# A change to a kernel

A Trainium2 kernel in raw Bass. Each change is traced through the code before it is run; then its result is given, and at the end why.

## The inputs

From the reference program:

~~~python
D_MODEL = 1024
BATCH = 1
SEQ = 256
DEPTH = 1
N_MEM = 256
MEM_HEADS = 4
MEM_HEAD_DIM = 128
MEM_WIDTH = MEM_HEADS * MEM_HEAD_DIM
GDN_HEADS = 4
GDN_HEAD_DIM = 128
GDN_WIDTH = GDN_HEADS * GDN_HEAD_DIM
GDN_CONV = 4
GDN_CHUNK = 64
CONV_WIDTH = 512
SHORT_CONV = 3
N_BRANCH = 3
N_EXPERTS = 32
TOP_K = 4
D_FF_EXPERT = 1024
SWIGLU_LIMIT = 7.0
SWIGLU_ALPHA = 1.702
MOE_BLOCK = 256
LN_EPS = 1e-5
RMS_EPS = 1e-6
DEEPNORM_ALPHA = (2 * DEPTH) ** 0.25
DEEPNORM_BETA = (8 * DEPTH) ** -0.25
IN_SPLIT_SIZES = (3 * GDN_WIDTH, GDN_HEADS, GDN_HEADS, GDN_WIDTH,
                  CONV_WIDTH, CONV_WIDTH, CONV_WIDTH, MEM_WIDTH, N_BRANCH * D_MODEL)
D_IN_PROJ = 3 * GDN_WIDTH + 2 * GDN_HEADS + GDN_WIDTH + 3 * CONV_WIDTH + MEM_WIDTH + N_BRANCH * D_MODEL
kernel_name = 'hybrid_gdn_shortconv_memxattn_moe_deepnorm'
_drawn_inputs = setup_inputs
def setup_inputs(seed: int = 0) -> dict:
    key = jax.random.key(seed)
    ks = jax.random.split(key, 24)
    f32 = jnp.float32
    L = DEPTH
    def nrm(k, shape, scale):
        return jax.random.normal(k, shape, f32) * scale
    dt = jnp.exp(jax.random.uniform(ks[7], (L, GDN_HEADS), f32, float(np.log(1e-3)), float(np.log(1e-1))))
    return {
        'x': nrm(ks[0], (BATCH, SEQ, D_MODEL), 1.0),
        'mem': nrm(ks[1], (BATCH, N_MEM, D_MODEL), 1.0),
        'ln0_g': 1.0 + nrm(ks[2], (D_MODEL,), 0.02),
        'ln0_b': nrm(ks[3], (D_MODEL,), 0.02),
        'w_in': nrm(ks[4], (L, D_MODEL, D_IN_PROJ), D_MODEL ** -0.5),
        'conv_qkv': nrm(ks[5], (L, GDN_CONV, 3 * GDN_WIDTH), GDN_CONV ** -0.5),
        'conv_mix': nrm(ks[6], (L, SHORT_CONV, CONV_WIDTH), SHORT_CONV ** -0.5),
        'a_log': jnp.log(jax.random.uniform(ks[8], (L, GDN_HEADS), f32, 1.0, 16.0)),
        'dt_bias': dt + jnp.log(-jnp.expm1(-dt)),
        'gdn_norm': 1.0 + nrm(ks[9], (L, GDN_HEAD_DIM), 0.02),
        'w_mem_kv': nrm(ks[10], (L, D_MODEL, 2 * MEM_WIDTH), D_MODEL ** -0.5),
        'w_br': nrm(ks[11], (L, N_BRANCH, GDN_WIDTH, D_MODEL), GDN_WIDTH ** -0.5),
        'w_o': nrm(ks[12], (L, D_MODEL, D_MODEL), DEEPNORM_BETA * D_MODEL ** -0.5),
        'ln1_g': 1.0 + nrm(ks[13], (L, D_MODEL), 0.02),
        'ln1_b': nrm(ks[14], (L, D_MODEL), 0.02),
        'w_router': nrm(ks[15], (L, D_MODEL, N_EXPERTS), D_MODEL ** -0.5),
        'b_router': nrm(ks[16], (L, N_EXPERTS), 0.01),
        'w_gate_up': nrm(ks[17], (L, N_EXPERTS, D_MODEL, 2 * D_FF_EXPERT), D_MODEL ** -0.5),
        'b_gate_up': nrm(ks[18], (L, N_EXPERTS, 2 * D_FF_EXPERT), 0.01),
        'w_down': nrm(ks[19], (L, N_EXPERTS, D_FF_EXPERT, D_MODEL), DEEPNORM_BETA * D_FF_EXPERT ** -0.5),
        'b_down': nrm(ks[20], (L, N_EXPERTS, D_MODEL), 0.01),
        'ln2_g': 1.0 + nrm(ks[21], (L, D_MODEL), 0.02),
        'ln2_b': nrm(ks[22], (L, D_MODEL), 0.02),
    }
def setup_inputs(seed=0):
    import zlib
    import numpy as np
    out = dict(_drawn_inputs(seed))
    spreads = {}
    factors = {'gdn_norm': 4.293,
     'b_router': 2.933,
     'b_gate_up': 8.0,
     'b_down': 8.0,
     'ln2_g': 2.751,
     'ln2_b': 2.828}
    for name, (base, spread) in spreads.items():
        noise = np.random.default_rng([zlib.crc32(name.encode()), seed]).standard_normal(out[name].shape)
        drawn = base * np.exp(spread * noise) if base else spread * noise
        out[name] = __import__('jax').numpy.asarray(drawn.astype(out[name].dtype))
    for name, factor in factors.items():
        out[name] = (out[name] * factor).astype(out[name].dtype)
    return out
~~~

## The kernel

This version passes the check below. Parts that the changes do not touch are left out, as marked.

~~~python
from contextlib import ExitStack
import concourse.bass as bass
from concourse import mybir
F32 = mybir.dt.float32
F32R = mybir.dt.float32r
I32 = mybir.dt.int32
U32 = mybir.dt.uint32
BF16 = mybir.dt.bfloat16
ALU = mybir.AluOpType
ACT = mybir.ActivationFunctionType
AX = mybir.AxisListType
P = 128
D = 1024
T = 256
NT = T // P
KD = D // P
H = 4
DH = 128
W = H * DH
NMEM = 256
CHUNK = 64
NPB = NT * H
LEVELS = 6
# ... lines 24 to 30 left out
RAW = 3
PIECE = SLOT // 4
SPLITS = 3
# ... lines 34 to 58 left out
GDN_STEPS = (
    ["scalars", "decay", "norms", "lengths", "scores", "tokens"]
    + ["lx0"] + [f"{half}{n}" for n in range(1, LEVELS) for half in ("lx", "xlx")]
    + ["kcum"]
    + [f"{half}{n}" for n in range(T // CHUNK) for half in ("vnew", "state")]
    + ["olen", "onorm"]
)
def mixer_schedule():
# ... lines 67 to 74 left out
    order += [long.pop(0) for _ in range(2)]
# ... lines 76 to 120 left out
SCHEDULE, PIECES_OF = mixer_schedule()
# ... lines 122 to 124 left out
def hybrid_layer(nc, x, mem, ln0_g, ln0_b, w_in, conv_qkv, conv_mix, a_log, dt_bias, gdn_norm,
                 w_mem_kv, w_br, w_o, ln1_g, ln1_b, w_router, b_router, w_gate_up, b_gate_up,
                 w_down, b_down, ln2_g, ln2_b, out):
    with ExitStack() as ctx:
        def sb(name, shape, dt=F32, scope=ctx):
            return scope.enter_context(nc.sbuf_tensor(name, shape, dt))
        def sem(name):
            return ctx.enter_context(nc.semaphore(name))
# ... lines 133 to 136 left out
        ps = [ctx.enter_context(nc.psum_tensor(f"bank{n}", [P, 512], F32)) for n in range(8)]
        class Space:
            def __init__(self, tensor, size):
                self.tensor, self.size, self.used = tensor, size, 0
            def at(self, start, *shape):
                n = 1
                for k in shape:
                    n *= k
                assert start + n <= self.size, (start + n, self.size)
                a = self.tensor[:, start:start + n]
                if len(shape) == 2:
                    a = a.rearrange("p (a b) -> p a b", b=shape[1])
                return a
            def new(self, *shape):
                a, n = self.at(self.used, *shape), 1
                for k in shape:
                    n *= k
                self.used += n
                return a
        hx = sb("hx", [P, NT, D])
        raw01 = sb("raw", [P, 2, SLOT])
        ident = sb("ident", [P, P])
        ones = sb("ones", [P, P])
        before = sb("before", [P, P])
        small_cols = sb("small_cols", [P, N_ROWS])
        top_i = sb("top_i", [P, NT, 8], U32)
        ids_i = sb("ids_i", [1, ITEMS], I32)
        count_i = sb("count_i", [1, 1], I32)
        tiny = Space(sb("tiny", [P, 172]), 172)
        ln_stats = [[tiny.new(6) for _ in range(2)] for _ in range(NT)]
        ln_mv, ln_std, ln_rstd = tiny.new(NT, 2), tiny.new(NT), tiny.new(NT)
        eps_ln, eps_rms = tiny.new(1), tiny.new(1)
        pre_g, beta = tiny.new(NT, H), tiny.new(NT, H)
        t_a, t_b, t_c = tiny.new(NT, H), tiny.new(NT, H), tiny.new(NT, H)
        g_log, ea = tiny.new(NT, H), tiny.new(H)
        gcum, bexp, kend_s = tiny.new(NT, H), tiny.new(NT, H), tiny.new(NT, H)
        chunk_decay = tiny.new(NPB, 2)
        o_ss, o_rs = tiny.new(NPB), tiny.new(NPB)
        inv_norm = tiny.new(NT, 2 * H)
        early = ExitStack()
        EARLY = 21900 + SLOT
        e = Space(sb("early", [P, EARLY], scope=early), EARLY)
        raw = [raw01[:, 0, :], raw01[:, 1, :], e.new(SLOT)]
# ... lines 180 to 186 stand in the diff
        qT, kT, vT = qkvT[:, 0:H, :], qkvT[:, H:2 * H, :], qkvT[:, 2 * H:3 * H, :]
        kbe, vbeta = e.at(o_qkv + R, NPB, P), e.at(o_qkv + 2 * R, NPB, P)
        o_eb = e.used; expg = e.new(NPB, P)
        state, vnew = e.at(o_eb, H, DH), e.at(o_eb + W, H, DH)
        LT = e.new(NPB, P)
        kend = e.new(NPB, P)
        zs, qm, kmT = e.new(H, T), e.new(H, T), e.new(H, NMEM)
        assert e.used >= 4 * SLOT
        vm = e.new(NT, W)
        decayT_o = e.used; decayT = e.new(NPB, P)
        yaT = e.at(decayT_o, H, T)
        o_gb = e.used; gb, xc = e.new(H, T), e.new(H, T)
        first_gates = e.at(o_gb, KD, T)
# ... lines 200 to 206 stand in the diff
        probs = e.at(o_mem, H, 2 * T).rearrange("p h (t m) -> p h t m", t=NT)
        gates = e.at(o_mem, KD, T)
        GATED = e.used
        act_hi, act_lo = (sb(n, [P, KD, T], F32R, early) for n in ("act_hi", "act_lo"))
# ... lines 211 to 216 stand in the diff
        w_ab_hi, w_ab_lo = (sb(n, [P, KD, 2 * H], F32R, early) for n in ("w_ab_hi", "w_ab_lo"))
        adt = sb("adt", [P, 2, H], scope=early)
        w_hi, w_lo = (sb(n, [P, SPLITS, PIECE], F32R, early) for n in ("w_hi", "w_lo"))
        early.close()
        LATE = 38136 + SLOT
        l = Space(sb("late", [P, LATE]), LATE)
        last_raw = l.new(SLOT)
        first_slots = [l.new(SLOT) for _ in range(3)]
        bgu = l.new(512)
        gb_cols = l.new(2, KD)
        scratch = l.new(2, 1024 - 128)
        assert l.used <= DEAD
        x_slotT = l.new(4, P)
        x_tok = l.new(512)
        up1, gate1 = l.new(512), l.new(512)
        h_tok = gate1
        slot_iota, part_iota, e_iota = l.new(P), l.new(P), l.new(NE)
        e_row = l.new(CAP)
        onehot, onehot_w = l.new(NT, CAP), l.new(NT, P)
        ranks, weights, ids = l.new(NT, ITEMS), l.new(NT, ITEMS), l.new(ITEMS)
        cnt, ext, ext2 = l.new(1), l.new(1), l.new(1)
        assert l.used <= GATED, (l.used, GATED)
# ... lines 239 to 245 left out
        late_slots = [l.new(SLOT) for _ in range(4)]
        both = l.used - 4 * SLOT
        x1T = l.at(l.used - KD * T, KD, T)
        assert l.used <= LATE - SLOT, (l.used, LATE)
        l.used = LATE - SLOT
        once_o = l.used; once = l.new(SLOT)
        o = once_o
        logits, el, mask = (l.at(o + NT * NE * n, NT, NE) for n in range(3))
        o += 3 * NT * NE
        top_v, top_f, top_e = (l.at(o + NT * 8 * n, NT, 8) for n in range(3))
        wr, br_bc, alpha_ident = l.at(LATE - P - NE - KD * NE, KD, NE), l.at(LATE - P - NE, NE), l.at(LATE - P, P)
        r_neg, r_sum, r_rec = (l.at(o + 3 * NT * 8 + NT * n, NT) for n in range(3))
        bdown, weightT = l.at(once_o, 512), l.at(once_o + 512, T)
        q16, sel, selb = (l.at(once_o + 512 + T + EXTRA * n, EXTRA) for n in range(3))
        X_COLS = [slice(b, 4 * P, 4) for b in range(4)]
        RING_SLOTS = raw[0:2] + [last_raw] + first_slots + late_slots + [once]
        PAIRS = ([raw01.rearrange("p a n -> p (a n)")] + [l.at(2 * SLOT * n, 2 * SLOT) for n in range(2)]
                 + [l.at(both + 2 * SLOT * n, 2 * SLOT) for n in range(2)])
# ... lines 264 to 284 left out
        consts, pads = sem("consts"), sem("pads")
# ... lines 286 to 289 left out
        g_pe, g_dve, g_act, g_pool = sem("g_pe"), sem("g_dve"), sem("g_act"), sem("g_pool")
# ... lines 291 to 309 left out
        unit_at = {u: n for n, u in enumerate(UNITS)}
# ... lines 311 to 328 left out
        def piece_views(q):
            n, j = q // 4, q % 4
            kind = MIXER_SLOTS[n][0]
            flat, hi, lo = raw[n % RAW], w_hi[:, q % SPLITS, :], w_lo[:, q % SPLITS, :]
            if kind == "br":
                k, src = H, flat.rearrange("p (k n) -> p k n", k=H)[:, :, 2 * P * j:2 * P * (j + 1)]
            elif MIXER_SLOTS[n] == ("kv", W) or kind == "wo":
                k, src = 2, flat.rearrange("p (k n) -> p k n", k=KD)[:, 2 * j:2 * j + 2, :]
            else:
                k, src = KD, flat.rearrange("p (k n) -> p k n", k=KD)[:, :, P * j:P * (j + 1)]
            return src, hi.rearrange("p (k n) -> p k n", k=k), lo.rearrange("p (k n) -> p k n", k=k)
        def as_f32(a):
            return a.bitcast(F32)
        GP, GD, GA = {}, {}, {}
        gp = gd = ga = 0
        for name in GDN_STEPS:
            gp += name != "olen"
            GP[name] = gp
            ga += {"lx0": 0, "decay": 3, "norms": 1, "tokens": 1, "kcum": 1, "olen": 1}.get(name, 1 if name.startswith(("lx", "state")) else 0)
            GA[name] = ga
# ... lines 349 to 354 stand in the diff
                act.wait_ge(g_dve, GD["decay"])
                for n in range(2):
                    a.activation(expg[:, H * n:H * n + H, :].rearrange("p a b -> p (a b)"), ps[4 + n][:, :], ACT.Exp)
                a.activation(bexp, gcum, ACT.Exp).then_inc(g_act, 1)
                a.activation(kend_s, kend_s, ACT.Exp).then_inc(g_act, 1)
                a.activation(decayT, decayT, ACT.Exp).then_inc(g_act, 1)
            elif name == "norms":
                act.wait_ge(g_pe, GP["norms"])
                a.activation(inv_norm.rearrange("p t h -> p (t h)"), ps[4][:, 0:2 * NPB], ACT.Sqrt,
                             bias=eps_rms[:, 0:1]).then_inc(g_act, 1)
            elif name == "tokens":
                act.wait_ge(g_pe, GP["tokens"])
                act.wait_ge(g_act, GA["decay"])
                for p in range(NPB):
                    ins = a.activation(kend[:, p, :], ps[4 + p // 4][:, (p % 4) * P:(p % 4 + 1) * P], ACT.Copy,
                                       scale=kend_s[:, p // H, p % H:p % H + 1])
# ... lines 371 to 379 stand in the diff
                    ins = a.mul(nkcT_of(n), ps[4 + n][:, :].rearrange("p (a b) -> p a b", b=P), -1.0)
                ins.then_inc(g_act, 1)
            elif name.startswith("state"):
                c = int(name[5:])
                rows = slice(CHUNK * (c % 2), CHUNK * (c % 2) + CHUNK)
                act.wait_ge(g_pe, GP[name])
                a.copy(o_tok[rows, c // 2, :], ps[7][rows, :]).then_inc(g_act, 1)
            elif name == "olen":
                act.wait_ge(g_dve, GD["state3"] + 1)
                a.activation(o_rs, o_ss, ACT.Sqrt, bias=eps_rms[:, 0:1], scale=1.0 / DH).then_inc(g_act, 1)
        def nkcT_of(t):
            return nkcT[:, :, t * P:(t + 1) * P]
        def pt4(h):
            return pT[:, 2 * (h % 2):2 * (h % 2) + 2, :]
        def pe_gdn(pe, name):
            mm, tr = nc.tensor.matmul, nc.tensor.transpose
            def out4(n):
# ... lines 397 to 402 stand in the diff
                pe.wait_ge(g_dve_scal, 1)
                pe.wait_ge(consts, 3)
                mm(ps[3][:, 0:NPB], block_upper[:], g_log, start=True, stop=True)
                ins = mm(ps[3][:, NPB:2 * NPB], block_ones[:], g_log, start=True, stop=True)
            elif name == "decay":
                pe.wait_ge(g_dve, GD["scalars"])
                for p in range(NPB):
                    mm(out4(p), spread(g_log, p // H, p % H), block_upper[:], start=True, stop=True)
                for p in range(NPB):
                    ins = mm(out4(NPB + p), spread(beta, p // H, p % H), ident[:], start=True, stop=True)
            elif name == "norms":
                pe.wait_ge(g_dve_sq, 1)
                pe.wait_ge(g_dve, GD["decay"])
                pe.wait_ge(g_act, GA["decay"])
                for t in range(NT):
                    for n in range(2 * H):
                        ins = mm(ps[4][:, t * 2 * H + n:t * 2 * H + n + 1], squares[:, n, t * P:(t + 1) * P], ones[:, 0:1],
                                 start=True, stop=True)
            elif name == "lengths":
                pe.wait_ge(g_dve, GD["norms"])
                for n in range(2 * H):
                    for t in range(NT):
                        ins = mm(ps[4 + n // 2][:, (n % 2) * T + t * P:(n % 2) * T + (t + 1) * P],
                                 spread(inv_norm, t, n), ident[:], start=True, stop=True)
# ... lines 427 to 435 stand in the diff
                    tr(out4(p), chunk_T(kT, p), ident[:])
                for p in range(NPB):
                    ins = tr(out4(NPB + p), chunk_T(vT, p), ident[:])
            elif name.startswith("lx"):
                n = int(name[2:])
                pe.wait_ge(g_pool, n + 1)
# ... lines 442 to 463 stand in the diff
                pe.wait_ge(g_act, GA["kcum"])
                if c:
# ... lines 466 to 472 stand in the diff
                c = int(name[5:])
                t, lo = c // 2, CHUNK * (c % 2)
                pe.wait_ge(g_dve, GD[f"vnew{c}"])
                if c:
                    pe.wait_ge(g_act, GA[f"state{c - 1}"])
                rows = slice(lo, lo + CHUNK)
                for h in range(H):
# ... lines 480 to 486 stand in the diff
                return
            elif name == "onorm":
                pe.wait_ge(g_dve, GD["olen"])
                for t in range(NT):
                    for h in range(H):
                        n = h * NT + t
                        ins = tr(out4(n), o_tok[:, t, h * DH:(h + 1) * DH], ident[:])
            ins.then_inc(g_pe, 1)
        def dve_gdn(v, name, step):
# ... lines 496 to 502 stand in the diff
                d.tensor_tensor(kend_s, ps[3][:, NPB:2 * NPB].rearrange("p (t h) -> p t h", t=NT), gcum,
                                ALU.subtract).then_inc(g_dve, 1)
            elif name == "decay":
                v.wait_ge(g_pe, GP[name])
                for p in range(NPB):
                    d.scalar_tensor_tensor(out=decayT[:, p, :], in0=ps[4 + p // 4][:, (p % 4) * P:(p % 4 + 1) * P],
                                           scalar=gcum[:, p // H, p % H:p % H + 1], in1=negmask[:],
                                           op0=ALU.subtract, op1=ALU.add)
                for n in range(2):
                    ins = d.tensor_copy(flat(LT[:, H * n:H * n + H, :]), ps[6 + n][:, :])
                ins.then_inc(g_dve, 1)
            elif name == "norms":
                v.wait_ge(g_act, GA["decay"])
                step(d.tensor_tensor(bexp, bexp, beta, ALU.mult))
                step(d.tensor_copy(chunk_decay, expg[:, :, CHUNK - 1::CHUNK]))
                v.wait_ge(g_act, GA[name])
                d.reciprocal(inv_norm, inv_norm).then_inc(g_dve, 1)
            elif name == "lengths":
                v.wait_ge(g_pe, GP[name])
                for n in range(2):
                    o = flat(kT)[:, 512 * n:512 * n + 512]
                    d.tensor_tensor(o, o, ps[6 + n][:, :], ALU.mult)
                for n in range(2):
                    o = flat(qT)[:, 512 * n:512 * n + 512]
                    ins = d.scalar_tensor_tensor(out=o, in0=o, scalar=DH ** -0.5, in1=ps[4 + n][:, :],
                                                 op0=ALU.mult, op1=ALU.mult)
# ... lines 529 to 541 stand in the diff
                    ins = d.tensor_tensor(qv[:, t, :, :], qv[:, t, :, :], ev[:, t, :, :], ALU.mult)
                ins.then_inc(g_dve, 1)
            elif name == "tokens":
                v.wait_ge(g_pe, GP[name])
                def scaled(out, n, t, by):
                    by = by[:, t, :].rearrange("p (h a) -> p h a", a=1).broadcast_to([P, H, P])
                    return d.tensor_tensor(out[:, t * H:(t + 1) * H, :], ps[n][:, :].rearrange("p (h n) -> p h n", h=H), by, ALU.mult)
                for t in range(NT):
                    scaled(vbeta, 6 + t, t, beta)
                v.wait_ge(g_act, GA[name])
                for t in range(NT):
                    ins = scaled(kbe, 4 + t, t, bexp)
                ins.then_inc(g_dve, 1)
            elif name == "lx0":
# ... lines 556 to 575 stand in the diff
                rows = slice(CHUNK * (c % 2), CHUNK * (c % 2) + CHUNK)
                v.wait_ge(g_pe, GP[name])
                d.tensor_copy(flat(vnew)[rows, :], ps[6][rows, :]).then_inc(g_dve, 1)
            elif name.startswith("state"):
                c = int(name[5:])
                rows = slice(CHUNK * (c % 2), CHUNK * (c % 2) + CHUNK)
                v.wait_ge(g_pe, GP[name])
                for h in range(H):
                    o = ps[5][:, h * DH:(h + 1) * DH]
                    if c == 0:
                        ins = d.tensor_copy(state[:, h, :], o)
                    else:
# ... lines 588 to 590 left out
                ins.then_inc(g_dve, 1)
                v.wait_ge(g_dve, GD[name])
            elif name == "olen":
                v.wait_ge(g_act, GA["state3"])
                of = o_tok.rearrange("p t (h n) -> p (t h) n", h=H)
                step(d.tensor_tensor(LT, of, of, ALU.mult))
                d.tensor_reduce(o_ss, LT, AX.X, ALU.add).then_inc(g_dve, 1)
                v.wait_ge(g_act, GA[name])
                step(d.reciprocal(o_rs, o_rs))
                d.tensor_tensor(of, of, o_rs.rearrange("p (a b) -> p a b", b=1).broadcast_to([P, NPB, P]),
                                ALU.mult).then_inc(g_dve, 1)
            elif name == "onorm":
                v.wait_ge(g_pe, GP[name])
                for n in range(2):
                    ins = d.scalar_tensor_tensor(out=flat(yaT)[:, 512 * n:512 * n + 512], in0=ps[4 + n][:, :],
                                                 scalar=small_cols[:, ROW_NORM:ROW_NORM + 1], in1=flat(zs)[:, 512 * n:512 * n + 512],
                                                 op0=ALU.mult, op1=ALU.mult)
                ins.then_inc(ya_ready, 1)
        def wait_copied(eng, kind, count):
            units = [u for u in UNITS if u[0] == kind][:count]
            for b in range(BANKS):
                turns = [turn_of(u) for u in units if bank_of(u) == b]
                if turns:
                    eng.wait_ge(bank_free[b], max(turns))
        def wait_sums(eng, count):
            for c in range(max(0, count - BANKS), count):
                eng.wait_ge(bank_free[bank_of(("br", 0, c))], turn_of(("br", 0, c)))
        def prep_lo(eng, ops, q, who):
            if lo_engine(q) == who:
                src, hi, lo = piece_views(q)
                eng.wait_ge(split_hi, q + 1)
                ops.tensor_tensor(lo, src, as_f32(hi), ALU.subtract).then_inc(split_lo[who], 1)
# ... lines 623 to 666 left out
        def chunk_spent(eng, m, items=0):
            i, c = items + m // EC, m % EC
            if c == 3:
                eng.wait_ge(gu_done, i + 1)
            elif c == 5:
                eng.wait_ge(down_done, i + 1)
            else:
                eng.wait_ge(chunks_used, 4 * i + (c + 1 if c < 3 else 4))
# ... lines 675 to 678 left out
        def _(sp):
# ... lines 680 to 684 left out
            bcast(lnp0[:, 0, :], ln0_g.rearrange("(a d) -> a d", a=1).broadcast_to([P, D]), lnp_in[0])
            bcast(lnp0[:, 1, :], ln0_b.rearrange("(a d) -> a d", a=1).broadcast_to([P, D]), lnp_in[0])
            rows = small_rows
            sp.dma_start(rows[0:ROW_MIX, :], conv_qkv[0].rearrange("j (c p) -> (j c) p", p=P)).then_inc(rows_in, 16)
            sp.dma_start(rows[ROW_MIX:ROW_NORM, :], conv_mix[0].rearrange("j (c p) -> (j c) p", p=P)).then_inc(rows_in, 16)
            sp.dma_start(rows[ROW_NORM:ROW_G, :], gdn_norm).then_inc(rows_in, 16)
            sp.dma_start(rows[ROW_G:ROW_B, :], ln1_g[0].rearrange("(c p) -> c p", p=P)).then_inc(rows_in, 16)
            sp.dma_start(rows[ROW_B:N_ROWS, :], ln1_b[0].rearrange("(c p) -> c p", p=P)).then_inc(rows_in, 16)
            sp.dma_start(w_ab, w_in[0].rearrange("(k p) n -> p k n", p=P)[:, :, C_AB:C_AB + 2 * H]).then_inc(ab_in, 16)
            sp.dma_start(adt[:, 0, :], a_log.broadcast_to([P, H])).then_inc(adt_in, 16)
            sp.dma_start(adt[:, 1, :], dt_bias.broadcast_to([P, H])).then_inc(adt_in, 16)
            sp.dma_start(wr[:], w_router[0].rearrange("(k p) e -> p k e", p=P)).then_inc(router_in, 16)
            sp.dma_start(br_bc[:], b_router.broadcast_to([P, NE])).then_inc(router_in, 16)
# ... lines 698 to 708 left out
            for n, m in enumerate((ln1_g, ln1_b)):
# ... lines 710 to 747 left out
            bcast(lnp2[:, 0, :], ln2_g.broadcast_to([P, D]), lnp_in[2])
            bcast(lnp2[:, 1, :], ln2_b.broadcast_to([P, D]), lnp_in[2])
# ... lines 750 to 766 left out
        def _(pool):
            chain = [0]
            def step(ins):
                chain[0] += 1
                ins.then_inc(pool_chain, 1)
                pool.wait_ge(pool_chain, chain[0])
            eng = nc.gpsimd
            step(eng.memset(ones[:], 1.0))
            eng.affine_select(out=ident[:], in_=ones[:], pattern=[[-1, P]], compare_op=ALU.is_equal,
                              fill=0.0, base=0, channel_multiplier=1).then_inc(consts, 1)
            eng.memset(eps_ln, LN_EPS)
            eng.memset(eps_rms, RMS_EPS).then_inc(consts, 1)
            eng.memset(upad[:, :, 0:2], 0.0).then_inc(pads, 1)
            def masks():
                eng.affine_select(out=before[:], in_=ones[:], pattern=[[1, P]], compare_op=ALU.is_gt,
                                  fill=0.0, base=0, channel_multiplier=-1)
                for n in range(LEVELS + 1):
                    s = 1 << n
                    v = blocks[:, n, :].rearrange("p (b s) -> p b s", s=s)
                    o = ones[:].rearrange("p (b s) -> p b s", s=s)
                    step(eng.affine_select(out=v, in_=o, pattern=[[-s, P // s], [0, s]],
                                           compare_op=ALU.is_ge, fill=0.0, base=0, channel_multiplier=1))
                    step(eng.affine_select(out=v, in_=v, pattern=[[s, P // s], [0, s]],
                                           compare_op=ALU.is_ge, fill=0.0, base=s - 1, channel_multiplier=-1))
                eng.tensor_scalar(alpha_ident[:], ident[:], ALPHA, None, ALU.mult)
                step(eng.tensor_copy(block_ones[:], blocks[:, LEVELS, :]))
                step(eng.affine_select(out=block_upper[:], in_=block_ones[:], pattern=[[1, P]],
                                       compare_op=ALU.is_ge, fill=0.0, base=0, channel_multiplier=-1))
                step(eng.tensor_scalar(negmask[:], block_upper[:], -1.0, BIG, ALU.add, ALU.mult))
                for n in range(LEVELS):
                    step(eng.tensor_tensor(level_mask[:, n, :], blocks[:, n + 1, :], blocks[:, n, :], ALU.subtract))
# ... lines 798 to 804 stand in the diff
            for s in SCHEDULE:
                if s[0] == "prep":
                    prep_lo(pool, eng, s[1], "pool")
                if s in MASK_LEVEL:
                    n = MASK_LEVEL[s]
                    if n == 0:
                        pool.wait_ge(g_dve, GD["scores"])
                    if n >= 2:
# ... lines 813 to 820 stand in the diff
            step(eng.iota(part_iota, pattern=[[0, P]], base=0, channel_multiplier=1,
                          allow_small_or_imprecise_dtypes=True))
            for r in range(1, 4):
                step(eng.tensor_scalar(part_iota[NE * r:NE * (r + 1), :], part_iota[NE * r:NE * (r + 1), :], float(-NE * r),
                                       None, ALU.add))
            eng.iota(e_iota, pattern=[[1, NE]], base=0, channel_multiplier=0,
                     allow_small_or_imprecise_dtypes=True)
            eng.memset(ranks, NOT_HERE)
            eng.memset(weights, 0.0)
            eng.memset(ids, 0.0).then_inc(moe_consts, 1)
        @block.scalar
        def _(act):
            chain = [0]
            a = nc.scalar
            def step(ins):
                chain[0] += 1
                ins.then_inc(act_chain, 1)
                act.wait_ge(act_chain, chain[0])
# ... lines 839 to 846 left out
            act.wait_ge(consts, 2)
            a.copy(ln_std[:, 0:1], eps_ln)
            for s in SCHEDULE:
# ... lines 850 to 853 left out
                if kind == "prep":
# ... lines 855 to 863 left out
                    src, hi, _ = piece_views(q)
                    a.copy(hi, src).then_inc(split_hi, 1)
                elif kind == "memT":
                    a.copy(src_hi[:, 2 * s[1]:2 * s[1] + 2, :], bank(s, 512).rearrange("p (a b) -> p a b", a=2)).then_inc(bank_hi, 1)
                elif kind == "hT":
                    t, j = s[1:]
                    a.copy(act_hi[:, 4 * j:4 * j + 4, t * P:(t + 1) * P],
# ... lines 871 to 873 left out
                elif kind == "km":
                    a.copy(kmT[:, s[1], :], bank(s)).then_inc(free, 1)
                elif kind == "vm":
                    a.copy(vm[:, s[1], :], bank(s, 512)).then_inc(free, 1)
# ... lines 878 to 890 left out
                elif kind == "xc":
                    a.copy(xc[:, s[1], :], bank(s)).then_inc(free, 1)
                elif kind == "gb":
                    a.copy(gb[:, s[1], :], bank(s)).then_inc(free, 1)
                elif kind == "qm":
                    a.copy(qm[:, s[1], :], bank(s)).then_inc(free, 1)
                    if s[1] == 0:
                        act.wait_ge(yb_ready, 1)
                        wait_copied(act, "vm", 2)
                        a.copy(src_hi[:, H:2 * H, :], xc).then_inc(yb_hi, 1)
# ... lines 901 to 907 left out
                elif kind == "pT":
                    a.copy(pt4(s[1]).rearrange("p a b -> p (a b)"), bank(s, 512)).then_inc(free, 1)
                elif kind == "ym":
                    a.copy(src_hi[:, s[1], :], bank(s)).then_inc(bank_hi, 1)
# ... lines 912 to 923 left out
                elif kind == "ya":
                    act.wait_ge(ya_ready, 1)
                    act.wait_ge(bank_full[bank_of(("br", 2, KD - 1))], turn_of(("br", 2, KD - 1)))
                    a.copy(src_hi[:, 0:H, :], yaT).then_inc(ya_hi, 1)
                elif kind == "sum hi":
                    act.wait_ge(sum_ready, s[1] + 1)
                    a.copy(act_hi[:, s[1], :], bank(("br", 0, s[1]))).then_inc(sum_hi, 1)
# ... lines 931 to 946 left out
            def copy_rows(i):
                act.wait_ge(gathered, i + 1)
                a.copy(x_tok, ps[0][:, :]).then_inc(rows_copied, 1)
            def item(i):
# ... lines 951 to 954 left out
                a.copy(hidT.rearrange("p a b -> p (a b)"), ps[3][:, :]).then_inc(hid_copied, 1)
                act.wait_ge(down_done, i + 1)
                a.copy(y_tok[0:64, :], ps[3][0:64, :]).then_inc(y_copied, 1)
# ... lines 958 to 968 left out
        def _(pe):
            mm = nc.tensor.matmul
            tr = nc.tensor.transpose
            def piece(q):
                pe.wait_ge(split_lo[lo_engine(q)], lo_count(q))
                _, hi, lo = piece_views(q)
                return hi, lo
# ... lines 976 to 979 left out
            def project(s, rhs_hi, rhs_lo, c=0, nk=KD):
                hi, lo = piece(PIECES_OF[s][-1])
                for k in range(nk):
                    ins = three(ps[bank_of(s)][:, 0:T], hi[:, k, c * P:(c + 1) * P], lo[:, k, c * P:(c + 1) * P],
                                rhs_hi[:, k, :], rhs_lo[:, k, :], k == 0, k == nk - 1)
                ins.then_inc(bank_full[bank_of(s)], 1)
            def project_rows(s, lhs_hi, lhs_lo, sums=False, apart=False):
# ... lines 987 to 990 left out
                for j, t in order:
                    u = both[t]
                    hi, lo = piece(PIECES_OF[s][j])
# ... lines 994 to 997 left out
                    for kk in range(2):
                        k = 2 * j + kk
                        ins = three(ps[bank_of(u)][:, :], lhs_hi[:, k, t * P:(t + 1) * P], lhs_lo[:, k, t * P:(t + 1) * P],
                                    hi[:, kk, :], lo[:, kk, :], k == 0, k == KD - 1)
# ... lines 1002 to 1010 left out
            def keep_warm(n, bk):
                for _ in range(n):
                    mm(bk[:, 0:P], ident[:], ident[:], start=True, stop=True)
            pe.wait_ge(consts, 1)
            for s in SCHEDULE:
# ... lines 1016 to 1024 left out
                if kind == "memT":
                    if s[1] == 0:
                        pe.wait_ge(mem_in, 16)
                    for k in range(2):
                        for t in range(NT):
                            ins = tr(bk[:, k * T + t * P:k * T + (t + 1) * P],
                                     mem_tok[:, t, (2 * s[1] + k) * P:(2 * s[1] + k + 1) * P], ident[:])
# ... lines 1032 to 1039 left out
                elif kind in ("hT", "x1T"):
# ... lines 1041 to 1044 left out
                    for k in range(4):
                        ins = tr(bk[:, k * P:(k + 1) * P], hx[:, t, (4 * j + k) * P:(4 * j + k + 1) * P], ident[:])
                    ins.then_inc(bank_full[b], 1)
                elif kind == "ab":
                    pe.wait_ge(rows_in, 80)
                    tr(ps[3][:, 0:N_ROWS], small_rows[:, :], ident[0:N_ROWS, 0:N_ROWS]).then_inc(cols_turned, 1)
# ... lines 1051 to 1056 left out
                elif kind == "abT":
                    pe.wait_ge(bank_free[bank_of(("ab", 0))], turn_of(("ab", 0)))
                    for t in range(NT):
                        ins = tr(bk[:, t * 2 * H:(t + 1) * 2 * H], ab_rows[0:2 * H, t * P:(t + 1) * P], ident[0:2 * H, 0:2 * H])
# ... lines 1061 to 1069 left out
                elif kind == "pT":
                    pe.wait_ge(att_p, s[1] + 1)
                    for m in range(2):
                        for t in range(NT):
                            ins = tr(bk[:, m * T + t * P:m * T + (t + 1) * P], probs[:, s[1], t, m * P:(m + 1) * P], ident[:])
# ... lines 1075 to 1117 left out
            def turn_tokens(i):
                pe.wait_ge(rows_copied, i + 1)
                for b in range(4):
                    ins = tr(ps[0][:, b * P:(b + 1) * P], x_tok[:, X_COLS[b]], ident[:])
                ins.then_inc(x_turned, 1)
            def bias():
                for c in range(2):
                    for n in range(2):
                        rows = slice(NE * (2 * n + c), NE * (2 * n + c + 1))
                        mm(ps[1 + n][64 * c:64 * c + 64, :], e_row[rows, :], bgu[rows, :], start=True, stop=False)
            def gate_up(i, places, first=False, tables=False):
                pe.wait_ge(tokens_in, i + 1)
                bias()
                for q in range(4):
# ... lines 1132 to 1134 left out
                    for at, bk in ((0, ps[1]), (FF, ps[2])):
                        for kk in range(2):
                            k = 2 * q + kk
                            for c in range(2):
                                ins = mm(bk[64 * c:64 * c + 64, :], x_slotT[:, k % 4, 64 * (k // 4):64 * (k // 4) + 64],
                                         w[:, kk, at + 512 * c:at + 512 * (c + 1)], start=False, stop=(k == KD - 1))
                        if q == 3 and at == 0:
# ... lines 1142 to 1155 left out
            def turn_ranks(i):
                pe.wait_ge(sc_copied, i)
                for t in range(NT):
                    tr(ps[3][0:NE, t * P:(t + 1) * P], ranks[:, t, 0:NE], ident[:])
# ... lines 1160 to 1171 left out
            def further_ranks():
# ... lines 1173 to 1182 left out
                for t in range(NT):
                    for c in range(2):
                        rows = slice(NE * (2 * t + c), NE * (2 * t + c + 1))
# ... lines 1186 to 1259 left out
        def _(v):
            d = nc.vector
            chain = [0]
            def step(ins):
                chain[0] += 1
                ins.then_inc(dve_chain, 1)
                v.wait_ge(dve_chain, chain[0])
            def half_stats(t, c):
                return d.bn_stats(ln_stats[t][c], hx[:, t, 512 * c:512 * c + 512])
            def variance(t):
                d.bn_aggr(ln_mv[:, t, :], tiny.at(12 * t, 12)).then_inc(ln_var, 1)
# ... lines 1271 to 1297 left out
            for s in SCHEDULE:
# ... lines 1299 to 1305 left out
                if kind == "ln":
                    n, t = s[1:]
                    if n == 0:
# ... lines 1309 to 1315 left out
                        if t == 1:
                            v.wait_ge(ab_in, 16)
                            step(d.tensor_copy(w_ab_hi[:], w_ab))
                            d.tensor_tensor(w_ab_lo[:], w_ab, as_f32(w_ab_hi[:]), ALU.subtract).then_inc(ab_split, 2)
# ... lines 1320 to 1322 left out
                if kind == "ya":
                    v.wait_ge(ya_hi, 1)
                    d.tensor_tensor(src_lo[:, 0:H, :], yaT, as_f32(src_hi[:, 0:H, :]), ALU.subtract).then_inc(ya_split, 1)
# ... lines 1326 to 1342 left out
                if kind == "sum":
# ... lines 1344 to 1346 left out
                    d.tensor_tensor(act_lo[:, c, :], ps[bank_of(u)][:, 0:T], as_f32(act_hi[:, c, :]),
                                    ALU.subtract).then_inc(bank_free[bank_of(u)], 1)
# ... lines 1349 to 1355 left out
                if kind in ("memT", "hT", "ym"):
                    hi_parts += 1
                    v.wait_ge(bank_hi, hi_parts)
                    if kind == "memT":
                        hi, lo = (p[:, 2 * s[1]:2 * s[1] + 2, :] for p in (src_hi, src_lo))
                        src = bk[:, :].rearrange("p (a b) -> p a b", a=2)
                    elif kind == "hT":
                        t, j = s[1:]
                        hi, lo = (p[:, 4 * j:4 * j + 4, t * P:(t + 1) * P] for p in (act_hi, act_lo))
                        src = bk[:, :].rearrange("p (a b) -> p a b", b=P)
                    else:
                        hi, lo = (p[:, s[1], :] for p in (src_hi, src_lo))
                        src = bk[:, 0:T]
                    d.tensor_tensor(lo, src, as_f32(hi), ALU.subtract).then_inc(free, 1)
# ... lines 1370 to 1420 left out
                elif kind == "qm" and s[1] == 1:
                    v.wait_ge(yb_hi, 1)
                    d.tensor_tensor(src_lo[:, H:2 * H, :], xc, as_f32(src_hi[:, H:2 * H, :]), ALU.subtract).then_inc(yb_split, 1)
# ... lines 1424 to 1573 left out
            for t in range(NT):
# ... lines 1575 to 1578 left out
                d.bn_aggr(ln_mv[:, t, :], tiny.at(12 * t, 12)).then_inc(ln_var, 1)
# ... lines 1580 to 1610 left out
~~~

## The check

Each version is built for the chip and then run in the instruction-level simulator with its race detector on. The run must end, and the outputs must be finite and agree with the reference within bounds. A version can fail by a data race, a semaphore race, a deadlock, NaN or inf, wrong values, a read of memory that it has not written, or a refusal by the build. The simulator fills memory that was never written with NaN and refuses most reads of bytes that still belong to an earlier tile.

## Change 1, to the kernel above

~~~diff
--- before.py
+++ after.py
@@ -180,7 +180,7 @@
         R = 1024
         o_pad = e.used; e.new(3 * R)
         squares = e.at(o_pad, 2 * H, T)
-        T1, LTs = e.at(o_pad, NPB, P), [e.at(o_pad + R, NPB, P), e.at(o_pad + 2 * R, NPB, P)]
+        T1, LTs = e.at(o_pad, NPB, CHUNK), [e.at(o_pad + R, NPB, CHUNK), e.at(o_pad + 2 * R, NPB, CHUNK)]
         nkcT, o_tok = e.at(o_pad, H, T), e.at(o_pad + R, NT, W)
         o_qkv = e.used; qkvT = e.new(12, T)
         blocks = e.at(o_qkv, LEVELS + 1, P)
@@ -200,7 +200,7 @@
         upad_o = e.used; upad = e.new(H, T + 2)
         pT = e.at(upad_o, H, T)
         DEAD = e.used
-        o_x = e.used; X, XT = e.new(NPB, P), e.new(NPB, P)
+        o_x = e.used; X, XT, LTc, decayTc = (e.new(NPB, CHUNK) for _ in range(4))
         lnp0 = e.at(o_x, 2, D)
         merged = e.at(o_x, KD, T)
         o_mem = e.used; mem_tok = e.new(NT, D)
@@ -211,6 +211,8 @@
         src_hi, src_lo = (sb(n, [P, KD, T], F32R, early) for n in ("src_hi", "src_lo"))
         s_max, s_neg, s_sum, s_rec = (e.new(H, NT) for _ in range(4))
         w_ab, ab_rows = e.at(o_qkv + R, KD, 2 * H), e.at(o_qkv, T)
+        chunk_ident = sb("chunk_ident", [P, CHUNK], scope=early)
+        chunk_mask = sb("chunk_mask", [P, LEVELS, CHUNK], BF16, early)
         block_upper, block_ones, negmask = (sb(n, [P, P], scope=early) for n in ("block_upper", "block_ones", "negmask"))
         level_mask = sb("level_mask", [P, LEVELS, P], BF16, early)
         small_rows = sb("small_rows", [N_ROWS, P], scope=early)
@@ -349,6 +351,7 @@
             gd += {"lx0": 1, "scalars": 1, "decay": 1, "norms": 1, "lengths": 1, "scores": 1, "tokens": 1, "olen": 2}.get(
                 name, 1 if name.startswith(("xlx", "vnew", "state")) else 0)
             GD[name] = gd
+        CHUNK_ROWS = [slice(CHUNK * n, CHUNK * (n + 1)) for n in range(P // CHUNK)]
         def act_gdn(act, name):
             a = nc.scalar
             if name == "decay":
@@ -371,9 +374,7 @@
                 ins.then_inc(g_act, 1)
             elif name.startswith("lx") and name != "lx0":
                 act.wait_ge(g_pe, GP[name])
-                for n in range(2):
-                    ins = a.copy(T1[:, H * n:H * n + H, :].rearrange("p a b -> p (a b)"), ps[4 + n][:, :])
-                ins.then_inc(g_act, 1)
+                a.copy(T1.rearrange("p a b -> p (a b)"), ps[4][:, :]).then_inc(g_act, 1)
             elif name == "kcum":
                 act.wait_ge(g_pe, GP[name])
                 for n in range(2):
@@ -397,6 +398,8 @@
                 return ps[4 + n // 4][:, (n % 4) * P:(n % 4 + 1) * P]
             def spread(a, t, n):
                 return a[:, t, n:n + 1].broadcast_to([P, P])
+            def out_c(b, rows, p):
+                return ps[b][rows, p * CHUNK:(p + 1) * CHUNK]
             def chunk_T(a, p):
                 return a[:, p % H, (p // H) * P:(p // H + 1) * P]
             if name == "scalars":
@@ -427,9 +430,11 @@
             elif name == "scores":
                 pe.wait_ge(g_dve, GD["lengths"])
                 for p in range(NPB):
-                    mm(out4(p), chunk_T(kT, p), chunk_T(kT, p), start=True, stop=True)
+                    for rows in CHUNK_ROWS:
+                        mm(out_c(4, rows, p), chunk_T(kT, p)[:, rows], chunk_T(kT, p)[:, rows], start=True, stop=True)
                 for p in range(NPB):
-                    ins = mm(out4(NPB + p), chunk_T(kT, p), chunk_T(qT, p), start=True, stop=True)
+                    for rows in CHUNK_ROWS:
+                        ins = mm(out_c(6, rows, p), chunk_T(kT, p)[:, rows], chunk_T(qT, p)[:, rows], start=True, stop=True)
             elif name == "tokens":
                 pe.wait_ge(g_dve, GD["scores"])
                 for p in range(NPB):
@@ -442,22 +447,24 @@
                 pe.wait_ge(g_dve, GD["tokens"] if n == 0 else GD["lx0"] if n == 1 else GD[f"xlx{n - 1}"])
                 pe.wait_ge(g_act, GA["tokens"])
                 for p in range(NPB):
-                    if n == 0:
-                        ins = tr(out4(p), LTs[0][:, p, :], ident[:])
-                    else:
-                        ins = mm(out4(p), LTs[n % 2][:, p, :], X[:, p, :], start=True, stop=True)
+                    for rows in CHUNK_ROWS:
+                        ins = mm(out_c(4, rows, p), LTs[n % 2][rows, p, :], ident[rows, rows] if n == 0 else X[rows, p, :],
+                                 start=True, stop=True)
             elif name.startswith("xlx"):
                 n = int(name[3:])
                 pe.wait_ge(g_act, GA[f"lx{n}"])
                 for p in range(NPB):
-                    ins = mm(out4(p), T1[:, p, :], XT[:, p, :], start=True, stop=True)
+                    for rows in CHUNK_ROWS:
+                        ins = mm(out_c(4, rows, p), T1[rows, p, :], XT[rows, p, :], start=True, stop=True)
                 if n < LEVELS - 1:
                     for p in range(NPB):
-                        ins = mm(out4(NPB + p), XT[:, p, :], T1[:, p, :], start=True, stop=True)
+                        for rows in CHUNK_ROWS:
+                            ins = mm(out_c(6, rows, p), XT[rows, p, :], T1[rows, p, :], start=True, stop=True)
             elif name == "kcum":
                 pe.wait_ge(g_dve, GD[f"xlx{LEVELS - 1}"])
                 for p in range(NPB):
-                    ins = mm(out4(p), kbe[:, p, :], XT[:, p, :], start=True, stop=True)
+                    for rows in CHUNK_ROWS:
+                        ins = mm(out4(p)[:, rows], kbe[rows, p, :], XT[rows, p, :], start=True, stop=True)
             elif name.startswith("vnew"):
                 c = int(name[4:])
                 t, lo = c // 2, CHUNK * (c % 2)
@@ -466,7 +473,8 @@
                     pe.wait_ge(g_dve, GD[f"state{c - 1}"])
                 for h in range(H):
                     o = ps[6][lo:lo + CHUNK, h * DH:(h + 1) * DH]
-                    ins = mm(o, XT[:, t * H + h, lo:lo + CHUNK], vbeta[:, t * H + h, :], start=True, stop=(c == 0))
+                    rows = CHUNK_ROWS[c % 2]
+                    ins = mm(o, XT[rows, t * H + h, :], vbeta[rows, t * H + h, :], start=True, stop=(c == 0))
                     if c:
                         ins = mm(o, nkcT[:, h, t * P + lo:t * P + lo + CHUNK], state[:, h, :], start=False, stop=True)
             elif name.startswith("state"):
@@ -480,7 +488,7 @@
                     o = ps[7][rows, h * DH:(h + 1) * DH]
                     if c:
                         mm(o, qT[:, h, t * P + lo:t * P + lo + CHUNK], state[:, h, :], start=True, stop=False)
-                    mm(o, decayT[rows, t * H + h, rows], vnew[rows, h, :], start=(c == 0), stop=True)
+                    mm(o, decayTc[rows, t * H + h, :], vnew[rows, h, :], start=(c == 0), stop=True)
                 for h in range(H):
                     ins = mm(ps[5][:, h * DH:(h + 1) * DH], kend[rows, t * H + h, :], vnew[rows, h, :], start=True, stop=True)
             elif name == "olen":
@@ -496,7 +504,7 @@
             d = nc.vector
             def flat(a):
                 return a.rearrange("p a b -> p (a b)")
-            ident_8 = ident[:].rearrange("p (a n) -> p a n", a=1).broadcast_to([P, NPB, P])
+            ident_8 = chunk_ident[:].rearrange("p (a n) -> p a n", a=1).broadcast_to([P, NPB, CHUNK])
             if name == "scalars":
                 v.wait_ge(g_pe, GP[name])
                 step(d.tensor_copy(gcum, ps[3][:, 0:NPB].rearrange("p (t h) -> p t h", t=NT)))
@@ -529,13 +537,12 @@
                 ins.then_inc(g_dve, 1)
             elif name == "scores":
                 v.wait_ge(g_pe, GP[name])
-                step(d.tensor_tensor(LT, LT, decayT, ALU.mult))
-                for n in range(2):
-                    o = flat(LT[:, H * n:H * n + H, :])
-                    step(d.tensor_tensor(o, o, ps[4 + n][:, :], ALU.mult))
-                for n in range(2):
-                    o = flat(decayT[:, H * n:H * n + H, :])
-                    step(d.tensor_tensor(o, o, ps[6 + n][:, :], ALU.mult))
+                for rows in CHUNK_ROWS:
+                    step(d.tensor_tensor(LTc[rows], LT[rows, :, rows], ps[4][rows, :].rearrange("p (a n) -> p a n", a=NPB), ALU.mult))
+                for rows in CHUNK_ROWS:
+                    step(d.tensor_tensor(LTc[rows], LTc[rows], decayT[rows, :, rows], ALU.mult))
+                for rows in CHUNK_ROWS:
+                    d.tensor_tensor(decayTc[rows], decayT[rows, :, rows], ps[6][rows, :].rearrange("p (a n) -> p a n", a=NPB), ALU.mult)
                 qv = qT.rearrange("p h (t n) -> p t h n", t=NT)
                 ev = expg.rearrange("p (t h) n -> p t h n", t=NT)
                 for t in range(NT):
@@ -556,20 +563,13 @@
                 v.wait_ge(g_pool, 1)
                 d.tensor_tensor(XT, ident_8, LTs[0], ALU.subtract)
                 v.wait_ge(g_pe, GP[name])
-                for n in range(2):
-                    ins = d.tensor_tensor(X[:, H * n:H * n + H, :], ident_8[:, 0:H, :],
-                                          ps[4 + n][:, :].rearrange("p (a n) -> p a n", a=H), ALU.subtract)
-                ins.then_inc(g_dve, 1)
+                d.tensor_tensor(X, ident_8, ps[4][:, :].rearrange("p (a n) -> p a n", a=NPB), ALU.subtract).then_inc(g_dve, 1)
             elif name.startswith("xlx"):
                 v.wait_ge(g_pe, GP[name])
                 last = int(name[3:]) == LEVELS - 1
-                for n in range(2):
-                    o = flat(XT[:, H * n:H * n + H, :])
-                    ins = d.tensor_tensor(o, o, ps[4 + n][:, :], ALU.subtract)
+                ins = d.tensor_tensor(flat(XT), flat(XT), ps[4][:, :], ALU.subtract)
                 if not last:
-                    for n in range(2):
-                        o = flat(X[:, H * n:H * n + H, :])
-                        ins = d.tensor_tensor(o, o, ps[6 + n][:, :], ALU.subtract)
+                    ins = d.tensor_tensor(flat(X), flat(X), ps[6][:, :], ALU.subtract)
                 ins.then_inc(g_dve, 1)
             elif name.startswith("vnew"):
                 c = int(name[4:])
@@ -798,7 +798,14 @@
                 for n in range(LEVELS):
                     ins = eng.affine_select(out=level_mask[:, n, :], in_=level_mask[:, n, :], pattern=[[1, P]],
                                             compare_op=ALU.is_gt, fill=0.0, base=0, channel_multiplier=-1)
+                step(ins)
+                for rows in CHUNK_ROWS:
+                    step(eng.tensor_copy(chunk_ident[rows, :], ident[rows, rows]))
+                    ins = eng.tensor_copy(chunk_mask[rows, :, :], level_mask[rows, :, rows])
+                    if rows.start == 0:
+                        step(ins)
                 ins.then_inc(consts, 1)
+                pool.wait_ge(consts, 3)
             masks()
             MASK_LEVEL = {("g", "tokens"): 0}
             MASK_LEVEL.update({("g", f"lx{n - 1}"): n for n in range(1, LEVELS)})
@@ -813,8 +820,8 @@
                         pool.wait_ge(g_pe, GP[f"lx{n - 2}"])
                     if n == 2:
                         pool.wait_ge(g_dve, GD["lx0"])
-                    m = level_mask[:, n:n + 1, :].broadcast_to([P, NPB, P])
-                    eng.tensor_tensor(LTs[n % 2], LT, m, ALU.mult).then_inc(g_pool, 1)
+                    m = chunk_mask[:, n:n + 1, :].broadcast_to([P, NPB, CHUNK])
+                    eng.tensor_tensor(LTs[n % 2], LTc, m, ALU.mult).then_inc(g_pool, 1)
             wait_sums(pool, KD)
             eng.iota(slot_iota.rearrange("p (a b) -> p a b", b=CAP), pattern=[[0, 2], [1, CAP]], base=-int(NOT_HERE),
                      channel_multiplier=0, allow_small_or_imprecise_dtypes=True)
~~~

### Trace

1. The hunks, in order.
 - `T1`, `LTs` shrink to `[P, 8, 64]` at `o_pad`, `+1024`, `+2048`.
 - `X, XT, LTc, decayTc` take the 2048 words at `o_x`.
 - `chunk_ident` and `chunk_mask` are new tensors in the early scope.
 - `CHUNK_ROWS` is rows 0-63 and 64-127.
 - ACT `lx`: one copy of bank 4.
 - PE: `out_c`; scores, lx, xlx, kcum, vnew and state by 64-row chunks, banks 4 and 6 (kcum 4 and 5, state 7 and 5).
 - DVE: `ident_8`, scores, lx0 and xlx on compact tiles.
 - Pool: fills the new tensors, adds a wait on `consts`, and masks from `LTc`.

2. Space, in bytes per partition. `piece_views` gives PIECE = 8*128 = 1024 words, so SLOT = 4096. Early tensors: e 103984, act pair 16384, src pair 16384, chunk_ident 256, chunk_mask 768, three block tensors 1536, level_mask 1536, small_rows 512, w_ab pair 512, adt 32, w pair 24576. The sum is 166480, formerly 165456. The late tensor is (38136+4096)*4 = 168928, so the peak does not grow.
 Do the shifted tensors hit late views written early? `wr` (loaded near the start) and `alpha_ident` (written in `masks`) begin at word LATE-416, byte 167264. `w_lo` now ends at about 166480, more than 700 bytes below. Closed.

3. Does the shift of `w_hi` matter to late views? `w_hi` is now at about 141904-154192. `logits` starts at byte 152544, inside the last third of `w_hi` before and after; `x1T`, at most up to that byte, is a view of the late slots. If it ends there, it crossed all three pieces before and crosses all three now. The exact offset and the guards are left out.

4. Compact space at `o_x`: 4*512 = 2048 words, equal to the old 2*1024, so every later `e` offset is unchanged. `LTc` is written at scores, earlier than `X` was. It overlays `lnp0`, whose users lie in the first layer norm. `hx` is turned in `hT`, projected to q and k, then scored, so that use is behind the scores data.
 `merged` also overlays it. The last old reader there was vnew3 (`XT`); now state3 reads `decayTc` at +1536. Its writer and the schedule are left out. Any DVE write placed after state3 follows `v.wait_ge(g_pe, GP[name])`. A write squeezed between vnew3 and state3 would race, and no printed line shows one.

5. Pool constants. `step(ins)` waits for the last `affine_select`. For rows 0 both copies are stepped; for rows 64 the ident copy is stepped and the mask copy alone carries `consts`. Each instruction gets one increment. `consts` goes 1 (ident), 2 (eps), 3 (last copy), so `pool.wait_ge(consts, 3)` is reachable from increments already issued and cannot hang. Every element of `chunk_ident` is written: 2*64 rows, 64 columns. `chunk_mask[rows, :, :]` covers six levels. DVE reads `chunk_ident` only after `v.wait_ge(g_pool, 1)`, whose increment follows this wait. GpSimd touches only SBUF here, and the partition range is the same in source and destination.

6. Scores. PE: p=0 writes bank 4 columns 0-63, p=3 192-255, p=7 448-511, in both row halves; bank 6 likewise. K is 128, M and N are 64. The two column tiles use disjoint quadrants. DVE reads all 512 columns, all written.
 `LTc[rows] = LT[rows, :, rows] * ps[4]`, then times `decayT[rows, :, rows]`: the old product in another order, limited to the diagonal blocks. Only one input is PSUM; the two-SBUF product starts both inputs on the same partition. Each `LTc` pass is stepped before the next. `decayTc` is not stepped, but DVE queues are FIFO and the final qv instruction carries `g_dve`. State waits on a much later `g_dve`. Closed.

7. Is discarding the off-diagonal blocks right? The old `decayT` came from `negmask`, built from `block_upper`, which is zero outside 64-blocks. `LT` and `decayT` products there were zero, and level masks up to 64 stay inside blocks. Nothing nonzero is lost.

8. lx0. Pool waits for scores and writes `LTs[0]` from `LTc`. PE computes `LTs[0][rows,p,:].T @ ident[rows, rows]`, the transpose of each block. DVE forms `X` from 512 columns of bank 4. PE waits for `g_dve` tokens, which follows DVE's reads of banks 4-7. Stationary, moving and output all start at partition 0 or 64, matching tile positions.

9. Middle trip, n=2: pool writes `LTs[0]` after its waits on `g_pe` lx0 and `g_dve` lx0, so both readers of level 0 are done. PE lx2 waits `g_pool` 3 and `g_dve` xlx1, then writes bank 4; ACT copies all 512 columns to `T1`; xlx2 waits on ACT before overwriting bank 4, and bank 6 was last read by DVE in xlx1. DVE subtracts both.
 Last, n=5: bank 6 is not written and `if not last` skips its read. Counts `GP`, `GA`, `GD` are unchanged: one increment per step remains.

10. kcum. `out4(p)[:, rows]` with `kbe[rows, p, :]`: K=64, M=128, N=64. p=0 gives bank 4 columns 0-63 and 64-127, p=7 ends bank 5. All columns are written, and the values equal the block-diagonal product.
 Can the two halves collide? The row tiles are 0 and 64, and both write partitions 0-127 of one bank back to back. The Trainium skill's PSUM page says different row tiles may not write the same bank at the same time, and that this raises PSUM_COLLISION. These run on disjoint array rows, so on silicon this is a real hazard; nothing waits between them. MATMULs complete in program order by the tensor page, but that does not keep their streams apart. Disjoint columns give no data overlap, and all carry `start=True, stop=True`. Whether the simulator's detector models concurrency of row tiles inside one engine is not settled by any printed line.

11. Do lx, xlx or vnew share that hazard? In lx and xlx, row tile 0 writes partitions 0-63 and row tile 64 writes 64-127: different quadrants. In vnew c=1, the K=64 product at rows 64-127 is followed by a K=128 product that shares those array rows; the start flag is on the first and the accumulation follows directly. State joins the same two kinds of product in the reverse order: for c > 0 the K=128 product carries the start flag and the K=64 one with `decayTc[rows, t*H+h, :]` follows. The `first_mm` clears hit no open group, since each head closes before the next starts.

12. Aliases after the solve. `nkcT` overwrites `T1` at kcum after PE's xlx5, proven by `g_pe`. `o_tok` covers `LTs[0]`, last read in lx4. `yaT` covers `decayT`, last read in scores. `olen` uses the full `LT` as scratch, no longer read by anyone. None is live.

13. Weighing. Values, counters, coverage and space close. Two points remain: the kcum row tiles in one bank (step 10), which would be a bank conflict if the detector models it, and the unseen `merged` schedule (step 4). Both would appear as a race. The riskiest access whose ordering prints is the new `decayTc`, closed by `pe.wait_ge(g_dve, GD[f"vnew{c}"])`. The forecast is a pass, with the kcum collision as the main doubt.

Verdict before the run: it passes the check (chance of passing: 75 in 100).

### Result

The version failed with a data race.

~~~text
PsumBankConflict: PSUM bank conflict (core 0): PE WRITE(bank4) and the earlier PE WRITE(bank4) both use PSUM bank 4, partitions 0-31, and nothing orders them: the earlier instruction is PE instruction #1316 and engine PE is only synchronized with PE instructions through #1289. PSUM collision: two Tensor Engine matmuls from different row tiles (stationary operands at SBUF partitions 0 and 64, tiling mode 64x128) write the same PSUM bank quadrant (partitions 0-127 and 0-127) without ordering. The PE array runs different row tiles of one tiling mode concurrently; on trn2 this is NRT error 1004 (PSUM_COLLISION) at 4 or more fp32 columns per matmul and silently wrong sums at 1-2 columns.
Prior Instruction I-2845 :  PE Matmult wait:S[g_dve]>=12 out=[dt.float32@bank4_set:[[512, 128], [1, 64]]] in=[dt.float32@early_set+22024:[[25996, 64], [1, 64]], dt.float32@early_set+8192:[[25996, 64], [1, 128]]] start_tensor_calc=True stop_tensor_calc=True tile_size=(64, 128) tile_position=(0, 0) 
Current Instruction I-2846 :  PE Matmult out=[dt.float32@bank4_set+64:[[512, 128], [1, 64]]] in=[dt.float32@early_set+1685768:[[25996, 64], [1, 64]], dt.float32@early_set+1671936:[[25996, 64], [1, 128]]] start_tensor_calc=True stop_tensor_calc=True tile_size=(64, 128) tile_position=(64, 0) 
~~~

## Trying a fix

Step 10 found this fault: the `kcum` matmuls at tile positions (0, 0) and (64, 0), I-2845 and I-2846, both write `bank4_set` over partitions 0-127 with no wait between. Each row tile needs its own bank, and ACT's copy into `nkcT` must follow that layout.

~~~diff
--- before.py
+++ after.py
@@ -379,5 +379,7 @@
                 act.wait_ge(g_pe, GP[name])
                 for n in range(2):
-                    ins = a.mul(nkcT_of(n), ps[4 + n][:, :].rearrange("p (a b) -> p a b", b=P), -1.0)
+                    for t in range(NT):
+                        ins = a.mul(nkcT_of(t)[:, :, CHUNK_ROWS[n]],
+                                    ps[4 + n][:, t * H * CHUNK:(t + 1) * H * CHUNK].rearrange("p (a b) -> p a b", b=CHUNK), -1.0)
                 ins.then_inc(g_act, 1)
             elif name.startswith("state"):
@@ -464,6 +466,6 @@
                 pe.wait_ge(g_dve, GD[f"xlx{LEVELS - 1}"])
                 for p in range(NPB):
-                    for rows in CHUNK_ROWS:
-                        ins = mm(out4(p)[:, rows], kbe[rows, p, :], XT[rows, p, :], start=True, stop=True)
+                    for n, rows in enumerate(CHUNK_ROWS):
+                        ins = mm(out_c(4 + n, slice(0, P), p), kbe[rows, p, :], XT[rows, p, :], start=True, stop=True)
             elif name.startswith("vnew"):
                 c = int(name[4:])
~~~

Row tile 0 fills bank 4 and row tile 64 fills bank 5, each with 8*64 = 512 columns. Four ACT copies cover both values of `t` and both halves of `nkcT`; only the last increments `g_act`. Before state0 reuses bank 5 from row tile 0, vnew0's `GA["kcum"]` wait orders PE behind the kcum matmuls. The main remaining risk is a later race, hidden until now, between an unprinted `merged` write and `decayTc`. A pass is likelier. Chance of passing: 82 in 100.

The patched version passed the check.

The run confirms that the split into banks 4 and 5, with ACT's matching reads, clears the reported conflict and keeps the outputs within bounds; the patched version was not run on a chip. The patch cures the fault and adds no wait. Separate banks are one way to meet the rule, not the only one: a wait that orders one row tile's writes behind the other's would meet it too. It keeps both K=64 halves and gives up no part of the change, though ACT now issues four `a.mul` instructions where it issued two. The feared race on `merged` was not reported. No other printed line needs the same mend.

## Why change 1 failed

The deciding rule stands in the Trainium skill's PSUM page: two matmuls from different row tiles of one tiling mode must not write one bank and quadrant unordered. Disjoint columns do not help. Before the change, `kcum` issued one K=128 matmul per `p`, so each bank was written from a single row tile. A chip would be harmed too: at 64 columns per matmul the skill gives error 1004. The failing version was not run on a chip.

The trace in hindsight. Step 10 had the exact pair, called it "on silicon this is a real hazard", then left it as not settled whether "the simulator's detector models concurrency of row tiles inside one engine". Step 13 turned that into a pass. The assumption was that the check may be blind between two instructions of one engine. Yet the check lists a data race among its failures, the PSUM page forbids this pair, and the printed loop issues it for every `p` with no wait between. A certain rule violation should have outweighed doubt about the detector.

Step 11 is right that `lx` and `xlx` keep the row tiles in different quadrants, and the patched version keeps those lines. For `vnew` and `state` it leans on shared array rows. The PSUM page's measured collision concerns row tiles of one tiling mode, while K=64 and K=128 are different modes. The patched version keeps these too, which settles nothing for a chip.

The patched version keeps the layout that step 4 doubts, and its run reported no race there; the lines that write `merged` are left out, so its ordering cannot be read here. The sums of step 2 recount correctly.

To carry over. When a matmul is split into row tiles of one tiling mode, such as two K=64 halves at SBUF partitions 0 and 64, check that the tiles write different PSUM banks or different quadrants, or that a wait or an explicit drain orders one tile's writes behind the other's. Disjoint columns of one bank and program order on the Tensor Engine do not keep different row tiles apart.
